# A change to a kernel

A Trainium2 kernel in Tile for eight cores. Each change is traced through the code before it is run; then its result is given, and at the end why.

## The inputs

From the reference program:

~~~python
D_MODEL = 2048
BATCH = 1
SEQ = 256
DEPTH = 1
N_META = 16
HEAD_DIM = 64
MIX_WIDTH = D_MODEL
RWKV_WIDTH = MIX_WIDTH // 2
SB_WIDTH = MIX_WIDTH - RWKV_WIDTH
RWKV_HEADS = RWKV_WIDTH // HEAD_DIM
SB_HEADS = SB_WIDTH // HEAD_DIM
DECAY_LORA = 64
ICLR_LORA = 64
GATE_LORA = 160
RWKV_COLS = 3 * RWKV_WIDTH + DECAY_LORA + ICLR_LORA + GATE_LORA
SB_COLS = 3 * SB_WIDTH
IN_COLS = RWKV_COLS + SB_COLS
D_FF = ((8 * D_MODEL // 3 + 255) // 256) * 256
CONV_WIDTH = 3
SB_BLOCK = 128
DEEPNORM_ALPHA = (2.0 * DEPTH) ** 0.25
DEEPNORM_BETA = (8.0 * DEPTH) ** -0.25
LN_EPS = 1e-5
GN_EPS = 64e-5
RMS_EPS = 1e-6
kernel_name = "hymba_rwkv7_stickbreak_deepnorm_convffn"
_first_inputs = setup_float32
_narrow_inputs = setup_float32
~~~

The reference program's inputs, by name, type and shape, before any split over the cores:

~~~text
x: bfloat16 [1, 256, 2048]
meta_tokens: bfloat16 [16, 2048]
emb_ln_g: bfloat16 [2048]
emb_ln_b: bfloat16 [2048]
w_in: bfloat16 [1, 2048, 6432]
rwkv_mu: bfloat16 [1, 3360]
rwkv_w0: bfloat16 [1, 1024]
rwkv_w2: bfloat16 [1, 64, 1024]
rwkv_a0: bfloat16 [1, 1024]
rwkv_a2: bfloat16 [1, 64, 1024]
rwkv_g2: bfloat16 [1, 160, 1024]
rwkv_k_k: bfloat16 [1, 1024]
rwkv_k_a: bfloat16 [1, 1024]
rwkv_r_k: bfloat16 [1, 16, 64]
rwkv_gn_g: bfloat16 [1, 1024]
rwkv_gn_b: bfloat16 [1, 1024]
sb_norm_g: bfloat16 [1, 1024]
w_out: bfloat16 [1, 2048, 2048]
ln1_g: bfloat16 [1, 2048]
ln1_b: bfloat16 [1, 2048]
ffn_w_up: bfloat16 [1, 2048, 11264]
ffn_conv_w: bfloat16 [1, 3, 5632]
ffn_conv_b: bfloat16 [1, 5632]
ffn_w_down: bfloat16 [1, 5632, 2048]
ln2_g: bfloat16 [1, 2048]
ln2_b: bfloat16 [1, 2048]
~~~

## The kernel

This version passes the check below. Parts that the changes do not touch are left out, as marked.

~~~python
import math
import ml_dtypes
import numpy as np
import concourse.bass as bass
import concourse.tile as tile
from concourse import mybir
AF = mybir.ActivationFunctionType
OP = mybir.AluOpType
BF = mybir.dt.bfloat16
F32 = mybir.dt.float32
GR = [list(range(8))]
T = 272
T0 = 14
N1 = T - T0
ALPHA = 2.0 ** 0.25
LAM = math.exp(-0.5)
CH = [(0, 96), (96, 192), (192, 272)]
D_FF = 5632
FF = 704
def input_shard_spec():
    A = ("core_a", "core_b", "hbm")
    return {
        "rwkv_w0": (None, A), "rwkv_a0": (None, A), "rwkv_k_k": (None, A), "rwkv_k_a": (None, A),
        "rwkv_gn_g": (None, A), "rwkv_gn_b": (None, A), "sb_norm_g": (None, A),
        "rwkv_w2": (None, None, A), "rwkv_a2": (None, None, A), "rwkv_g2": (None, None, A),
        "rwkv_r_k": (None, A, None), "w_out": (None, None, A),
        "ffn_conv_w": (None, None, A), "ffn_conv_b": (None, A), "ffn_w_down": (None, A, None),
    }
class _Consts:
    def __init__(self):
        self.cols, self.off, self.n = [], {}, 0
    def add(self, name, a):
        b = np.zeros((128, a.shape[1]), np.float32)
        b[: a.shape[0]] = a
        self.off[name] = (self.n, a.shape[1])
        self.cols.append(b)
        self.n += a.shape[1]
    def table(self):
        return np.concatenate(self.cols, axis=1)
def _consts():
# ... lines 41 to 67 left out
    return c, f
def kernel(tc, ins, outs):
    _kernel(tc, ins, outs)
def _kernel(tc, ins, outs, dbg=None):
    nc = tc.nc
    V, S, G, P = nc.vector, nc.scalar, nc.gpsimd, nc.tensor
# ... lines 74 to 77 left out
    with tc.sbuf_pool(name="sb", bufs=1) as pool, tc.psum_pool(name="ps", bufs=1) as pp, tc.manual_schedule():
        def sb(name, shape, dt=BF, tag=None, bufs=None):
            if tag is None:
                return pool.tile(shape, dt, name=name)
            return pool.tile(shape, dt, name=name, tag=tag, bufs=bufs)
        def ps(shape=(128, 512), dt=F32, tag="ps"):
            return pp.tile(list(shape), dt, name=tag, tag=tag, bufs={"ps": 4, "pz": 2, "pj": 2}[tag])
        def dump(name, ap):
            if dbg is not None and name in dbg:
                nc.sync.dma_start(out=dbg[name][:], in_=ap)
        pid = nc.sync.partition_id()
# ... lines 89 to 95 left out
        rA, rB, rC, rD = sb("rA", [32, 128]), sb("rB", [32, 128]), sb("rC", [64, 128]), sb("rD", [32, 128])
# ... lines 97 to 99 left out
        CF = sb("cf", [128, cf.n], F32)
# ... lines 101 to 105 left out
        W = {}
        Wall = sb("Wall", [128, 6, 16, 128], tag="big", bufs=1)
        CB = sb("cb", [128, cb.n])
        def loadw(n, o):
            W[n] = Wall[:, len(W)]
            nc.sync.dma_start(out=W[n], in_=w_in[:, bass.ds(pid * 128 + o, 128)].rearrange("(k p) n -> p k n", p=128))
        C = lambda n: CB[0:96 if n[0] in "ml" else 128, cb.off[n][0]: cb.off[n][0] + cb.off[n][1]]
        Cf = lambda n: CF[:, cf.off[n][0]: cf.off[n][0] + cf.off[n][1]]
        idt = sb("idt", [128, 128])
        ident = idt[:]
        G.memset(ident, 1.0)
        G.affine_select(ident, ident, [[1, 128]], OP.is_equal, 0.0, base=0, channel_multiplier=-1)
        V.memset(rB[:], 0.0)
        V.memset(rC[:], 0.0)
        V.memset(rD[:], 0.0)
        eps = sb("eps", [128, 5], F32)
        V.memset(eps[:, 0:1], 1e-5)
        V.memset(eps[:, 1:2], 64e-5)
        V.memset(eps[:, 2:3], 1e-6)
        V.memset(eps[:, 4:5], 40.0)
        V.memset(eps[:, 3:4], 8 * math.log(2.0))
        mu = ins["rwkv_mu"]
        w2a2 = sb("w2a2", [128, 128])
        G.dma_start(out=rB[0:3, :], in_=mu[0, 0:3072].rearrange("(k c) -> k c", c=1024)[:, bass.ds(pidg * 128, 128)])
        G.dma_start(out=rB[3:5, :], in_=mu[0, 3072:3328].rearrange("(k p) -> k p", p=128))
        for r, n in ((5, "rwkv_w0"), (6, "rwkv_a0"), (7, "rwkv_k_k"), (8, "rwkv_k_a")):
            G.dma_start(out=rB[r:r + 1, :], in_=ins[n][0:1, :])
        G.dma_start(out=rB[9:10, 0:32], in_=mu[0:1, 3328:3360])
        G.dma_start(out=w2a2[0:64, :], in_=ins["rwkv_w2"][0])
        G.dma_start(out=w2a2[64:128, :], in_=ins["rwkv_a2"][0])
        nc.sync.dma_start(out=CB[:], in_=tab[:, :])
        G.memset(Wall[0:1, 0, 0, 0:1], 0.0)
        loadw("k", 1024)
        loadw("r", 0)
        loadw("v", 2048)
        loadw("sq", 3360)
        loadw("sk", 4384)
        loadw("sv", 5408)
        nc.sync.dma_start(out=rD[0:1, :], in_=ins["rwkv_r_k"][0:1, :, :].rearrange("a h d -> a (h d)"))
        for r, n in ((1, "rwkv_gn_g"), (2, "rwkv_gn_b"), (3, "sb_norm_g")):
            nc.sync.dma_start(out=rD[r:r + 1, :], in_=ins[n][0:1, :])
        g2 = sb("g2", [128, 2, 128])
        nc.sync.dma_start(out=g2[:, 0, :], in_=ins["rwkv_g2"][0, 0:128, :])
        nc.sync.dma_start(out=g2[0:32, 1, :], in_=ins["rwkv_g2"][0, 128:160, :])
        wo = sb("wo", [128, 16, 256])
        nc.sync.dma_start(out=wo[:], in_=ins["w_out"][0].rearrange("(k p) n -> p k n", p=128))
        wu = sb("wu", [128, 16, 1408])
        w_up = ins["ffn_w_up"][0]
        nc.sync.dma_start(out=wu[:, :, 0:704], in_=w_up[:, bass.ds(pid * FF, FF)].rearrange("(k p) n -> p k n", p=128))
        nc.sync.dma_start(out=wu[:, :, 768:1408], in_=w_up[:, bass.ds(pid * FF + D_FF, 640)].rearrange("(k p) n -> p k n", p=128))
        nc.sync.dma_start(out=wu[:, :, 704:768], in_=w_up[:, bass.ds(pid * FF + D_FF + 640, 64)].rearrange("(k p) n -> p k n", p=128))
        nc.sync.dma_start(out=rC[0:16, :], in_=ins["ln1_g"][0, :].rearrange("(k p) -> k p", p=128))
        nc.sync.dma_start(out=rC[16:32, :], in_=ins["ln1_b"][0, :].rearrange("(k p) -> k p", p=128))
        for i in range(3):
            nc.sync.dma_start(out=rC[32 + 6 * i: 37 + 6 * i, :], in_=ins["ffn_conv_w"][0, i, 0:640].rearrange("(k p) -> k p", p=128))
            nc.sync.dma_start(out=rC[37 + 6 * i: 38 + 6 * i, 0:64], in_=ins["ffn_conv_w"][0, i:i + 1, 640:704])
        nc.sync.dma_start(out=rC[50:55, :], in_=ins["ffn_conv_b"][0, 0:640].rearrange("(k p) -> k p", p=128))
        nc.sync.dma_start(out=rC[55:56, 0:64], in_=ins["ffn_conv_b"][0:1, 640:704])
        nc.sync.dma_start(out=rC[56:58, :], in_=ins["ln1_g"][0, bass.ds(pid * 256, 256)].rearrange("(k p) -> k p", p=128))
        st = sb("st", [128, 9, 6], F32)
        mv = sb("mv", [128, 3, 2], F32)
        rstd = sb("rstd", [128, 3], F32)
        nmr = sb("nmr", [128, 3], F32)
        def rs_nm(i):
            S.activation(rstd[:, i:i + 1], mv[:, i, 1:2], AF.Ln, bias=eps[:, 0:1])
            S.activation(rstd[:, i:i + 1], rstd[:, i:i + 1], AF.Exp, scale=-0.5)
        def nrm(i, *aps):
            V.scalar_tensor_tensor(nmr[:, i:i + 1], mv[:, i, 0:1], -1.0, rstd[:, i:i + 1], OP.mult, OP.mult)
            for ap in aps:
                V.tensor_scalar(ap, ap, rstd[:, i:i + 1], nmr[:, i:i + 1], OP.mult, OP.add)
        hTf = sb("hT", [128, 16, T + 2], tag="hT", bufs=1)
        hT = hTf[:, :, 2:T + 2]
        TP = 288
        cs = sb("cs", [128, 3, 97], F32)
        sg = sb("sg", [128, TP], F32)
        km, rm = sb("km", [128, TP], F32), sb("rm", [128, TP], F32)
        rn, aa = sb("rn", [128, TP], F32, "q1", 1), sb("aa", [128, TP], F32)
        vm = sb("vm", [128, TP])
        for t_ in (sg, km, rm, rn, aa, vm):
            G.memset(t_[:, T:TP], 0.0)
        V.memset(cs[:, :, 0:1], 0.0)
        wm = ps(tag="pj")
        for i in range(12):
            P.matmul(wm[:], lhsT=ident, rhs=x0[:, 512 * (i % 4):512 * (i % 4) + 512], start=True, stop=True)
        for c in range(4):
            V.bn_stats(st[:, c, :], x0[:, 512 * c:512 * c + 512])
        V.bn_aggr(mv[:, 0, :], st[:, 0:4, :])
        rs_nm(0)
        junk = hTf[:].rearrange("p k t -> p (k t)")[:, 0:1024]
        ac = sb("ac", [128, 2], F32)
        S.activation(junk, x1[:, 1024:2048], AF.Identity, scale=1.0 / 2048, accum_out=ac[:, 0:1])
        S.activation(junk, x1[:, 1024:2048], AF.Square, scale=2048.0 ** -0.5, accum_out=ac[:, 1:2])
        for c in range(2):
            V.bn_stats(st[:, 4 + c, :], x1[:, 512 * c:512 * c + 512])
        G.memset(hTf[:, :, 0:2], 0.0)
        V.bn_aggr(mv[:, 1, :], st[:, 4:6, :])
        V.bn_stats(st[:, 8, :], xm[:])
# ... lines 203 to 206 left out
        mp = ps(tag="pj")
        P.matmul(mp[:, 0:2], lhsT=Cf("avg8"), rhs=me[:], start=True, stop=True)
        rp = ps([128, 1024], BF, "pz")
# ... lines 210 to 218 left out
        KT = ((0, 3), (3, 6), (6, 9), (9, 13), (13, 16))
        pts = []
        for i, (k0, k1) in enumerate(KT):
            pt = ps([128, 4, 256], BF, "ps" if i < 4 else "pj")
# ... lines 223 to 225 left out
        wm = ps(tag="pz")
# ... lines 227 to 241 left out
        pm = ps([128, 1024], BF, "pz")
# ... lines 243 to 260 left out
        dump("hT", hT[:])
        rp2 = ps([128, 1024], BF, "pj")
        P.transpose(rp2[:, 0:32], rB[:], ident[0:32, 0:32])
        colB = sb("colB", [128, 32], F32)
        V.tensor_copy(colB[:], rp2[:, 0:32])
# ... lines 266 to 268 left out
        V.tensor_scalar(omm[:, 6:7], colB[:, 8:9], -1.0, 1.0, OP.mult, OP.add)
        colD = sb("colD", [128, 32], F32)
        colC = sb("colC", [128, 64], F32)
        def allgather(dst, src, pat="R p f -> S p R f"):
            with tc.collective(replica_groups=GR, shared_outs=[dst], sems=1) as cc:
                (r,) = cc.sems
                inc = cc.remote_dma_broadcast_einops(dst, src, remote_sem=r, repeat=pat)
                cc.wait_inc(r, inc, acquire=[dst])
        def proj(a, w, lo, n, ks=range(16)):
            for k in ks:
                P.matmul(a[0:n, 0:T], lhsT=w[:, k, lo:lo + n], rhs=hT[:, k, :], start=k == 0, stop=k == 15)
            return a
        def mixa(t, a, i, n, eng):
            if eng == "act":
                S.activation(t[0:n, 0:T], a[0:n, 0:T], AF.Identity, scale=omm[0:n, i:i + 1])
            else:
                V.tensor_scalar(t[0:n, 0:T], a[0:n, 0:T], omm[0:n, i:i + 1], None, OP.mult)
        def mixb(t, a, i, n, o=None):
            o = t if o is None else o
            m = colB[0:n, i:i + 1] if i < 5 else colD[0:n, 4:5]
            V.scalar_tensor_tensor(o[0:n, 1:T], a[0:n, 0:T - 1], m, t[0:n, 1:T], OP.mult, OP.add)
        yrw = sb("yrw", [128, N1])
        ysb = sb("ysb", [128, N1])
        gg = sb("gg", [128, T])
        qT, kT = sb("qT", [128, T]), sb("kT", [128, T])
        vt = sb("vt", [128, 3, 128])
        VK = (0, 128, 144)
        def projs():
            for n, dst in (("sq", qT), ("sk", kT)):
                a = ps(tag="pj")
                for j in range(0, 16, 4):
                    proj(a, W[n], 0, 128, range(j, j + 4))
                    yield
                if n == "sq":
                    S.mul(dst[:], a[:, 0:T], 0.125)
                else:
                    S.copy(dst[:], a[:, 0:T])
            for i in range(3):
                a = ps(tag="pj")
                for j in range(0, 16, 8):
                    for k in range(j, j + 8):
                        P.matmul(a[:, 0:128], lhsT=hT[:, k, VK[i]:VK[i] + 128], rhs=W["sv"][:, k, :], start=k == 0, stop=k == 15)
                    yield
                S.copy(vt[:, i, :], a[:, 0:128])
            a = ps(tag="pj")
            P.matmul(a[:, 0:T], lhsT=g2[:, 0, :], rhs=LG[:, :, 0, :], start=True, stop=False)
            P.matmul(a[:, 0:T], lhsT=g2[0:32, 1, :], rhs=LG[0:32, :, 1, :], start=False, stop=True)
            yield
            S.copy(gg[:], a[:, 0:T])
            state["gg"] = True
        def attn():
            HD = (slice(0, 64), slice(64, 128))
            z, e, s0, A0 = [], [], [], []
            W1 = T + 160
            def scores(d, st):
                a = ps(tag="pz")
                P.matmul(a[:, 0:T], lhsT=kT[d, 0:128], rhs=qT[d, :], start=True, stop=False)
                P.matmul(a[:, T:T + 144], lhsT=kT[d, 128:256], rhs=qT[d, 128:T], start=False, stop=False)
                P.matmul(a[:, T + 144:W1], lhsT=kT[d, 144:272], rhs=qT[d, 256:T], start=False, stop=st)
                return a
            def mask(t):
                for o in (0, T):
                    G.affine_select(t[:, o:o + 128], t[:, o:o + 128], [[1, 128]], OP.is_gt, 0.0, base=0, channel_multiplier=-1)
                l = t[:, T + 144:W1]
                G.affine_select(l, l, [[1, 16]], OP.is_gt, 0.0, base=112, channel_multiplier=-1)
                G.affine_select(l, l, [[0, 16]], OP.is_ge, 0.0, base=-112, channel_multiplier=1)
            for h in range(2):
                z.append(scores(HD[h], True))
                e.append(sb("e%d" % h, [128, W1], F32, "fgt", 2))
                s0.append(sb("s0%d" % h, [128, W1], BF, "fsv", 2))
                A0.append(sb("a0%d" % h, [128, W1], BF, "fsl", 2))
            yield
            for h in range(2):
                S.activation(e[h][:], z[h][:, 0:W1], AF.Relu, scale=-1.0, bias=eps[:, 4:5])
                yield
                S.activation(e[h][:], e[h][:], AF.Exp, scale=-1.0, bias=eps[:, 4:5])
                yield
                S.activation(e[h][:], e[h][:], AF.Ln, bias=1.0)
                yield
            for h in range(2):
                V.tensor_tensor(s0[h][:], z[h][:, 0:W1], e[h][:], OP.max)
                yield
                mask(s0[h])
            yield
            Z = []
            for h in range(2):
                a = scores(HD[h], False)
                s1, s2 = s0[h][:, T:T + 144], s0[h][:, T + 144:W1]
                P.matmul(a[:, 0:T], lhsT=C("ntri"), rhs=s0[h][:, 0:T], start=False, stop=False)
                P.matmul(a[:, 128:T], lhsT=C("nones"), rhs=s1, start=False, stop=False)
                P.matmul(a[:, 256:T], lhsT=C("nones"), rhs=s2, start=False, stop=False)
                P.matmul(a[:, T:W1], lhsT=C("ntri"), rhs=s0[h][:, T:W1], start=False, stop=False)
                P.matmul(a[:, T + 128:T + 144], lhsT=C("nones"), rhs=s2, start=False, stop=True)
                Z.append(a)
                yield
            for h in range(2):
                S.activation(A0[h][:], Z[h][:, 0:W1], AF.Exp)
                yield
                mask(A0[h])
            yield
            po = ps(tag="pz")
            for h in range(2):
                d = HD[h]
                P.matmul(po[d, 0:T], lhsT=vt[:, 0, d], rhs=A0[h][:, 0:T], start=True, stop=False)
                P.matmul(po[d, 128:T], lhsT=vt[:, 1, d], rhs=A0[h][:, T:T + 144], start=False, stop=False)
                P.matmul(po[d, 256:T], lhsT=vt[:, 2, d], rhs=A0[h][:, T + 144:W1], start=False, stop=True)
                yield
            osq = sb("osq", [128, T])
            S.activation(osq[:], po[:, 0:T], AF.Square)
            yield
            pv = ps(tag="pj")
            P.matmul(pv[:, 0:T], lhsT=C("blk64"), rhs=osq[:], start=True, stop=True)
            yield
            ors = sb("ors", [128, T], F32)
            S.activation(ors[:], pv[:, 0:T], AF.Ln, bias=eps[:, 2:3])
            S.activation(ors[:], ors[:], AF.Exp, scale=-0.5)
            yield
            V.scalar_tensor_tensor(ysb[:], po[:, T0:T], colD[:, 3:4], ors[:, T0:T], OP.mult, OP.mult)
            dump("ysb", ysb[:])
        state = {}
        sproj, sattn = projs(), attn()
        def pump(which="ab"):
            if "a" in which:
                next(sproj, None)
            if "b" in which:
                next(sattn, None)
        l1 = sb("l1", [128, T], F32, "q2", 1)
        a1 = proj(ps(), wl, 0, 128)
        hO = sb("hO", [128, 16, 35])
        G.tensor_copy(hO[:], hTf[:, :, bass.ds(pidg * 34 + 1, 35)])
        mixa(l1, a1, 3, 128, "act")
        mixb(l1, a1, 3, 128)
        pg = ps(tag="pj")
        lo_ = sb("lo", [128, 2, 34], F32)
        lgo = sb("lgo", [128, 2, 34])
        G.memset(lgo[:, 1, :], 0.0)
        GN = ((128, 128), (256, 32))
        for j, (o, n) in enumerate(GN):
            for k in range(16):
                P.matmul(pg[0:n, 35 * j:35 * j + 35], lhsT=wl[:, k, o:o + n], rhs=hO[:, k, :], start=k == 0, stop=k == 15)
# ... lines 409 to 417 left out
        px = ps(tag="pz")
        P.matmul(px[:, 0:T], lhsT=w2a2[0:64, :], rhs=la[0:64, :], start=True, stop=True)
        S.activation(sg[:, 0:T], px[:, 0:T], AF.Sigmoid, bias=colB[:, 5:6])
        pa = ps(tag="pz")
# ... lines 422 to 429 left out
        mixa(km, ak, 1, 128, "dve")
        mixb(km, ak, 1, 128)
        ksq = sb("ksq", [128, T])
        S.activation(ksq[:], km[:, 0:T], AF.Square, scale=colB[:, 7:8])
        ar = proj(ps(), W["r"], 0, 128, range(13))
        pk = ps(tag="pz")
        P.matmul(pk[:, 0:T], lhsT=C("blk"), rhs=ksq[:], start=True, stop=True)
        proj(ar, W["r"], 0, 128, range(13, 16))
        E = sb("E", [128, 3, 97], F32)
        Ei = sb("Ei", [128, 3, 96], F32)
        S.activation(Ei[:], cs[:, :, 1:97], AF.Exp, scale=LAM)
        S.activation(E[:], cs[:], AF.Exp, scale=-LAM)
        V.tensor_scalar(rn[:, 0:T], pk[:, 0:T], 1e-24, 65536.0, OP.max, OP.mult)
        t1 = sb("t1", [128, TP], F32)
        G.tensor_scalar(t1[:], aa[:], colB[:, 8:9], omm[:, 6:7], OP.mult, OP.add)
        kp = sb("kp", [128, TP], F32)
        G.tensor_tensor(kp[:], km[:], t1[:], OP.mult)
        S.activation(rn[:, 0:T], rn[:, 0:T], AF.Ln)
        S.activation(rn[:, 0:T], rn[:, 0:T], AF.Exp, scale=-0.5, bias=eps[:, 3:4])
        mixa(rm, ar, 0, 128, "act")
        r3 = lambda ap: ap.rearrange("p (c t) -> p c t", c=3)
        G.tensor_tensor(r3(aa[:]), r3(aa[:]), Ei[:], OP.mult)
        kE, kA = sb("kE", [128, TP], F32), sb("kA", [128, TP], F32)
        KR = sb("KR", [128, 2, TP])
        BK = sb("BK", [128, 2, TP])
# ... lines 455 to 457 left out
        V.tensor_tensor(BK[:, 0, :], kA[:], rn[:], OP.mult)
        G.tensor_tensor(r3(BK[:, 1, :]), r3(kp[:]), Ei[:], OP.mult)
        LG = sb("LG", [128, 8, 2, 34])
        allgather(LG[:].rearrange("p r a t -> p r (a t)"), lgo[:].rearrange("p a t -> p (a t)"))
        av_ = proj(ps(), W["v"], 0, 128)
        vm32 = sb("vm32", [128, T], F32)
        mixa(vm32, av_, 2, 128, "act")
        rk = sb("rk", [128, T])
        rkw = sb("rkw", [128, 128])
        pump("a")
        pump("a")
        NH = 96
        CS = [(0, 96), (96, 192), (192, 288)]
        GA, XN, XT, NI, TK, RH = [], [], [], [], [], []
        for c, (a, b) in enumerate(CS):
            nx = sb("nx%d" % c, [96, 2, 2, 96])
            xt_ = sb("xt%d" % c, [96, 2, 96])
            for h in range(2):
                d = slice(64 * h, 64 * h + 64)
                pq = ps()
                P.matmul(pq[0:96, 0:96], lhsT=BK[d, 0, a:b], rhs=KR[d, 0, a:b], start=True, stop=True)
                P.matmul(pq[0:96, 96:192], lhsT=KR[d, 0, a:b], rhs=BK[d, 0, a:b], start=True, stop=True)
                V.tensor_tensor(nx[:, h].rearrange("p s t -> p (s t)"), pq[0:96, 0:192], C("m2"), OP.mult)
            nf = nx[:].rearrange("p h s t -> p (h s) t")
            if c == 0:
                V.tensor_tensor(nf, nf, C("id4")[0:96].rearrange("p (s t) -> p s t", s=4), OP.add)
            else:
                G.affine_select(nf, nf, [[0, 4], [1, 96]], OP.not_equal, 1.0, base=0, channel_multiplier=-1)
            NI.append(nx[:, :, 0, :]); XN.append(nx[:, :, 1, :]); XT.append(xt_[:])
            if c == 1:
                pd = ps([128, 1024], BF, "pz")
                P.transpose(pd[:, 0:32], rD[:], ident[0:32, 0:32])
                S.copy(colD[:], pd[:, 0:32])
            if c != 1:
                V.tensor_tensor(xt_[:], nx[:, :, 0, :], C("lv1t").unsqueeze(1).broadcast_to([96, 2, 96]), OP.mult)
            if c == 1:
                mixb(vm32, av_, 2, 128, vm)
                G.tensor_copy(vm[:, 0:1], vm32[:, 0:1])
                V.tensor_tensor(xt_[:], nx[:, :, 0, :], C("lv1t").unsqueeze(1).broadcast_to([96, 2, 96]), OP.mult)
            pump("a")
            pump("a")
        def gram2(c):
            a, b = CS[c]
            ga = sb("ga%d" % c, [96, 2, 3, 96])
            for h in range(2):
                d = slice(64 * h, 64 * h + 64)
                pq = ps()
                P.matmul(pq[0:96, 0:96], lhsT=BK[d, 0, a:b], rhs=KR[d, 1, a:b], start=True, stop=True)
                P.matmul(pq[0:96, 96:288], lhsT=BK[d, 1, a:b], rhs=KR[d, :, a:b], start=True, stop=True)
                V.tensor_tensor(ga[:, h].rearrange("p s t -> p (s t)"), pq[0:96, 0:288], C("m3"), OP.mult)
            GA.append(ga)
            pq = ps()
            for h in range(2):
                d = slice(64 * h, 64 * h + 64)
                P.matmul(pq[0:96, d], lhsT=ga[:, h, 1, :], rhs=TK[c][:, 0, d], start=True, stop=True)
            rh = sb("rh%d" % c, [96, 128])
            S.copy(rh[:], pq[0:96, 0:128])
            RH.append(rh)
        def toks(c):
            a, b = CS[c]
            pt = ps()
            nt = 4 if c else 3
            for i, (x, w) in enumerate(((vm[:], C("cen")), (BK[:, 0, :], ident), (BK[:, 1, :], ident), (KR[:, 0, :], ident))[:nt]):
                P.matmul(pt[0:96, 128 * i:128 * i + 128], lhsT=x[:, a:b], rhs=w, start=True, stop=True)
            tk = sb("tk%d" % c, [96, nt, 128])
            S.copy(tk[:].rearrange("p a b -> p (a b)"), pt[0:96, 0:128 * nt])
            TK.append(tk)
        for li, m in enumerate((2, 4, 8, 16, 32, 64)):
            PB = []
            for c in range(3):
                pq = ps()
                for h in range(2):
                    P.matmul(pq[0:96, h * 96:h * 96 + 96], lhsT=NI[c][:, h, :], rhs=XN[c][:, h, :], start=True, stop=True)
                pbt = sb("pb%d_%d" % (m, c), [96, 2, 96], BF, "pb%d" % c, 2)
                V.tensor_tensor(pbt[:], pq[0:96, 0:192].rearrange("p (h t) -> p h t", h=2), C("lv%d" % m).unsqueeze(1).broadcast_to([96, 2, 96]), OP.mult)
                PB.append(pbt)
            if li == 0:
                mixb(rm, ar, 0, 128)
                V.tensor_tensor(r3(KR[:, 1, :]), r3(rm[:]), E[:, :, 1:97], OP.mult)
                G.tensor_tensor(rk[:], rm[:, 0:T], kp[:, 0:T], OP.mult)
                G.tensor_scalar(rkw[:], C("blk"), colD[:, 0:1], None, OP.mult)
            pump("a")
            for c in range(3):
                pbt = PB[c]
                pr = ps()
                if m < 64:
                    for h in range(2):
                        P.matmul(pr[0:96, h * 192:h * 192 + 96], lhsT=XT[c][:, h, :], rhs=pbt[:, h, :], start=True, stop=True)
                        P.matmul(pr[0:96, h * 192 + 96:h * 192 + 192], lhsT=pbt[:, h, :], rhs=XT[c][:, h, :], start=True, stop=True)
                    xn_ = sb("x%d_%d" % (m, c), [96, 2, 2, 96], BF, "xl%d" % c, 2)
                    (S.copy if c != 1 else V.tensor_copy)(xn_[:].rearrange("p h z t -> p (h z t)"), pr[0:96, 0:384])
                    XN[c], XT[c] = xn_[:, :, 0, :], xn_[:, :, 1, :]
                else:
                    for h in range(2):
                        P.matmul(pr[0:96, h * 96:h * 96 + 96], lhsT=pbt[:, h, :], rhs=XT[c][:, h, :], start=True, stop=True)
                    xn_ = sb("x%d_%d" % (m, c), [96, 2, 96])
                    (S.copy if c != 1 else V.tensor_copy)(xn_[:].rearrange("p h t -> p (h t)"), pr[0:96, 0:192])
                    XT[c] = xn_[:]
            pump("b")
            if li < 3:
                toks(li)
            if 2 <= li < 5:
                gram2(li - 2)
            if li < 2:
                pump("a")
            pump("b")
            if li >= 2:
                pump("b")
        py = ps(tag="pz")
        bon = sb("bon", [128, T], F32)
        ysq = sb("ysq", [128, T])
        grs = sb("grs", [128, T], F32, "q2", 1)
        gt = sb("gt", [128, T], F32, "q3", 1)
        HS = (slice(0, 64), slice(64, 128))
        def outs_(c, u, S_):
            a, b = CS[c]
            for h, d in enumerate(HS):
                P.matmul(py[d, a:b], lhsT=TK[c][:, 0, d], rhs=GA[c][:, h, 2, :], start=True, stop=False)
                P.matmul(py[d, a:b], lhsT=u[:, d], rhs=GA[c][:, h, 0, :], start=False, stop=c == 0)
            if c:
                P.matmul(py[:, a:b], lhsT=S_[:], rhs=KR[:, 1, a:b], start=False, stop=True)
        def bonus():
            pb = ps(tag="pj")
            P.matmul(pb[:, 0:T], lhsT=rkw[:], rhs=rk[:], start=True, stop=True)
            V.tensor_tensor(bon[:], pb[:, 0:T], vm[:, 0:T], OP.mult)
            G.tensor_scalar(bon[:], bon[:], colD[:, 2:3], None, OP.add)
            G.tensor_tensor(bon[:], bon[:], gg[:], OP.mult)
        def gnorm(a, b):
            S.activation(ysq[:, a:b], py[:, a:b], AF.Square)
            V.scalar_tensor_tensor(gt[:, a:b], py[:, a:b], colD[:, 1:2], gg[:, a:b], OP.mult, OP.mult)
            yield
            pv = ps(tag="pj")
            P.matmul(pv[:, 0:b - a], lhsT=C("blk64"), rhs=ysq[:, a:b], start=True, stop=True)
            S.activation(grs[:, a:b], pv[:, 0:b - a], AF.Ln, bias=eps[:, 1:2])
            S.activation(grs[:, a:b], grs[:, a:b], AF.Exp, scale=-0.5)
            yield
            lo = max(a, T0)
            V.tensor_tensor(gt[:, lo:b], gt[:, lo:b], grs[:, lo:b], OP.mult)
            V.tensor_tensor(yrw[:, lo - T0:b - T0], gt[:, lo:b], bon[:, lo:b], OP.add)
        def wmat(c):
            pw = ps()
            for h, d in enumerate(HS):
                P.matmul(pw[d, 0:96], lhsT=TK[c][:, 3, d], rhs=XT[c][:, h, :], start=True, stop=True)
            wt = sb("wt%d" % c, [128, 96])
            S.copy(wt[:], pw[:, 0:96])
            return wt
        def upre(c):
            pu = ps()
            for h, d in enumerate(HS):
                P.matmul(pu[0:96, d], lhsT=XT[c][:, h, :], rhs=RH[c][:, d], start=h == 0, stop=c == 0 and h == 1)
            return pu
        def ufin(c, pu):
            u = sb("u%d" % c, [96, 128])
            V.tensor_scalar(u[:], pu[0:96, 0:128], -1.0, None, OP.mult)
            return u
        def spre(c, S_):
            pS = ps()
            P.matmul(pS[:, 0:128], lhsT=TK[c][:, 2, :], rhs=TK[c][:, 0, :], start=True, stop=False)
            if S_ is not None:
                P.matmul(pS[:, 0:128], lhsT=ident, rhs=S_[:], start=False, stop=False)
            return pS
        def sfin(c, pS, u):
            P.matmul(pS[:, 0:128], lhsT=TK[c][:, 1, :], rhs=u[:], start=False, stop=True)
            s2 = sb("S%d" % c, [128, 128])
            V.scalar_tensor_tensor(s2[:], pS[:, 0:128], E[:, c, 96:97], C("blk"), OP.mult, OP.mult)
            return s2
        pu0 = upre(0)
        u0 = ufin(0, pu0)
        pS0 = spre(0, None)
        w1 = wmat(1)
        pu1 = upre(1)
        S0 = sfin(0, pS0, u0)
        w2 = wmat(2)
        pump("ab")
        while "gg" not in state:
            pump("a")
        P.matmul(pu1[0:96, 0:128], lhsT=w1[:], rhs=S0[:], start=False, stop=True)
        u1 = ufin(1, pu1)
        bonus()
        pu2 = upre(2)
        pS1 = spre(1, S0)
        outs_(0, u0, None)
        pump("b")
        S1 = sfin(1, pS1, u1)
        outs_(1, u1, S0)
        gnA = gnorm(0, 192)
        next(gnA)
        P.matmul(pu2[0:96, 0:128], lhsT=w2[:], rhs=S1[:], start=False, stop=True)
        u2 = ufin(2, pu2)
        pump("b")
        next(gnA)
        outs_(2, u2, S1)
        gnB = gnorm(192, T)
        next(gnB)
        next(gnA, None)
        next(gnB)
        next(gnB, None)
        for _ in range(40):
            pump("ab")
        dump("yrw", yrw[:])
        ES = sb("ES", [128, 2, 8, N1], tag="es", bufs=1)
        esb, erw = ES[:, 0], ES[:, 1]
        NA = 192 - T0
        def gather(pairs):
            with tc.collective(replica_groups=GR, shared_outs=[d for d, _, _ in pairs], sems=len(pairs)) as cc:
                incs = [cc.remote_dma_broadcast_einops(d, x, remote_sem=r, repeat=pat) for r, (d, x, pat) in zip(cc.sems, pairs)]
                for r, i, (d, _, _) in zip(cc.sems, incs, pairs):
                    cc.wait_inc(r, i, acquire=[d])
        PAT = "R p f -> S p R f"
        gather([(esb, ysb[:], PAT), (erw[:, :, 0:NA], yrw[:, 0:NA], PAT), (erw[:, :, NA:N1], yrw[:, NA:N1], PAT)])
        pc_ = ps([128, 1024], BF, "pj")
        P.transpose(pc_[:, 0:64], rC[:], ident[0:64, 0:64])
        V.tensor_copy(colC[:], pc_[:, 0:64])
        U = sb("U", [128, 8, 2, N1 + 2], tag="wl", bufs=1)
        G.tensor_copy(U[:, :, :, N1:N1 + 1], colC[:, 0:16].rearrange("p (r m) -> p r m", m=2).unsqueeze(3))
        G.tensor_copy(U[:, :, :, N1 + 1:N1 + 2], colC[:, 16:32].rearrange("p (r m) -> p r m", m=2).unsqueeze(3))
        ub, uq, ug = sb("ub", [128, 2, N1]), sb("uq", [128, 2, N1]), sb("ug", [128, 2, N1])
        hown = sb("hown", [128, 2, N1])
        V.tensor_copy(hown[:], hTf[:, bass.ds(pidv * 2, 2), T0 + 2:T + 2])
        onesb = sb("onesb", [128, 128])
        V.memset(onesb[:], 1.0)
        wm = ps(tag="pj")
        for i in range(9):
            P.matmul(wm[:], lhsT=ident, rhs=hTf[:].rearrange("p k t -> p (k t)")[:, 0:512], start=True, stop=True)
        wa = [ps(), ps()]
        for m in range(2):
            for k in range(8, 16):
                P.matmul(wa[m][:, 0:N1], lhsT=wo[:, k, 128 * m:128 * m + 128], rhs=esb[:, k - 8, :], start=k == 8, stop=False)
        for m in range(2):
            for k in range(8):
                P.matmul(wa[m][:, 0:NA], lhsT=wo[:, k, 128 * m:128 * m + 128], rhs=erw[:, k, 0:NA], start=False, stop=False)
        for m in range(2):
            for k in range(8):
# ... lines 691 to 694 left out
        strow = sb("strow", [1, 2, 2 * N1])
        for i, t in enumerate((ub, uq)):
            a = ps()
            for m in range(2):
                P.matmul(a[0:1, 0:N1], lhsT=onesb[:, 0:1], rhs=t[:, m, :], start=m == 0, stop=m == 1)
            S.copy(strow[:, 0, i * N1:(i + 1) * N1], a[0:1, 0:N1])
            V.tensor_tensor(strow[:, 1, i * N1:(i + 1) * N1], a[0:1, 0:N1], strow[:, 0, i * N1:(i + 1) * N1], OP.subtract)
        S8 = sb("S8", [8, 4 * N1])
        gather([(U[:, :, 0, 0:N1], ug[:, 0, :], PAT), (U[:, :, 1, 0:N1], ug[:, 1, :], PAT), (S8[:], strow[:].rearrange("p a f -> p (a f)"), "R p f -> S (R p) f")])
        wd = sb("wd", [128, 6, 2048], tag="big", bufs=1)
        G.memset(wd[0:1, 0, 0:1], 0.0)
        nc.sync.dma_start(out=wd[:, 0:5, :], in_=ins["ffn_w_down"][0, 0:640, :].rearrange("(k p) n -> p k n", p=128))
        nc.sync.dma_start(out=wd[0:64, 5, :], in_=ins["ffn_w_down"][0, 640:704, :])
        bc = {}
        for n in ("ln1_g", "ln1_b", "ln2_g", "ln2_b"):
            bc[n] = sb("bc_" + n, [128, 512])
            for g in range(4):
                nc.sync.dma_start(out=bc[n][32 * g:32 * g + 32, :], in_=ins[n][0:1, 512 * g:512 * g + 512].broadcast_to([32, 512]))
        S8v = S8[:].rearrange("p (a i f) -> p a i f", a=2, i=2)
        mean, rs1, mr1 = sb("mean", [128, T], F32, "q5", 1)[:, 0:N1], sb("rs1", [128, T], F32, "q6", 1)[:, 0:N1], sb("mr1", [128, T], F32, "q7", 1)[:, 0:N1]
        def stats1():
            p1, p2 = ps(tag="pj"), ps(tag="pj")
            for i, p_ in enumerate((p1, p2)):
                for z in range(2):
                    P.matmul(p_[:, 0:N1], lhsT=onesb[0:8, :], rhs=S8v[:, z, i, :], start=z == 0, stop=z == 1)
            S.mul(mean[:], p1[:, 0:N1], 1.0 / 2048)
            S.activation(mr1[:], mean[:], AF.Square)
            V.scalar_tensor_tensor(rs1[:], p2[:, 0:N1], 1.0 / 2048, mr1[:], OP.mult, OP.subtract)
# ... lines 723 to 730 left out
        def own():
            G.tensor_copy(uo[:], U[:].rearrange("p r m f -> p (r m) f")[:, :, bass.ds(pidg * 32 + 2, 32)])
            for g in range(4):
                G.tensor_copy(ro[:, 0, g, :], rs1[0:1, bass.ds(pidg * 32 + 2, 32)])
                G.tensor_copy(ro[:, 1, g, :], mr1[0:1, bass.ds(pidg * 32 + 2, 32)])
        def residual():
            pr = ps(tag="pz")
# ... lines 738 to 742 left out
            pr = ps(tag="pz")
# ... lines 744 to 759 left out
        def up(lo):
            a = ps(tag=rot.pop(0))
            for k in list(range(0, 16, 2)) + list(range(1, 16, 2)):
                P.matmul(a[:, 0:N1 + 2], lhsT=wu[:, k, lo:lo + 128], rhs=Uk[:, k, :], start=k == 0, stop=k == 15)
            return a
        TS = (5, 0, 1, 2, 3, 4)
# ... lines 766 to 769 left out
        def finish(t, n, vt_, sl_, pv_, vo):
            V.scalar_tensor_tensor(act[0:n, t, :], vt_, pv_[vo, N1 + 1:N1 + 2], sl_, OP.subtract, OP.mult)
# ... lines 772 to 805 left out
        PA = sb("PA", [128, 4, 2, 512], tag="hT", bufs=1)
        RE = sb("RE", [128, 4, 2, 512], tag="es", bufs=1)
        KD = (5, 0, 1, 2, 3, 4)
        dn = {}
        def down(j, t, ks):
            if (j, t) not in dn:
                dn[j, t] = ps()
            for k in ks:
                n = 64 if k == 5 else 128
                P.matmul(dn[j, t][:], lhsT=av[0:n, k, t], rhs=wv[0:n, k, j], start=k == 5, stop=k == 4)
        def fold(j):
            rd = ps(tag="pz")
            for g in range(4):
                for t in range(2):
                    P.matmul(rd[32 * g:32 * g + 32, 0:128], lhsT=sel[:, t, :], rhs=RE[:, j, t, 128 * g:128 * g + 128], start=t == 0, stop=t == 1)
            V.tensor_tensor(ss[:, 128 * j:128 * j + 128], rd[:, 0:128], res[:, 128 * j:128 * j + 128], OP.add)
            V.bn_stats(st2[:, j, :], ss[:, 128 * j:128 * j + 128])
# ... lines 823 to 832 left out
            incs = [cc.remote_dma_broadcast_einops(RE[:, j], PA[:, j], remote_sem=cc.sems[j], rearrange="R (S i) t c -> S (R i) t c", sizes={"S": 8, "i": 16}) for j in range(4)]
# ... lines 834 to 849 left out
        FIN = sb("fin", [128, 2, 8, 256], tag="xf", bufs=1)
# ... lines 851 to 865 left out
~~~

## The check

Each version is built for the chip and then run in the instruction-level simulator with its race detector on. The run must end, and the outputs must be finite and agree with the reference within bounds. A version can fail by a data race, a semaphore race, a deadlock, NaN or inf, wrong values, a read of memory that it has not written, or a refusal by the build. The simulator fills memory that was never written with NaN and refuses most reads of bytes that still belong to an earlier tile. Tile gives a tile its slot at its first write; tiles of one tag take their slots in the order in which the code first writes them, while other ready work may be reordered; a deadlock over slots is found when the kernel is built. The race detector takes semaphore waits and drains, with what follows from them, as order. Queue order serves between TensorE's matmuls and transposes, except in the row-tile case below; on another engine it does not order a compute instruction's write after an earlier compute instruction's read, whatever the distance. It also counts as data races, when nothing orders them, two engines on one PSUM bank and 32-partition quadrant, reads included; two matmuls from different row tiles of one tiling mode into one bank and quadrant; and two Pool instructions in which different Q7 cores both read or both write the same 16 partitions, the cores being counted from each operand's start partition. A wait on an engine's compute instruction covers its earlier compute instructions. Most reads of SBUF or PSUM bytes last written under another tensor's name are refused, padding included.

## Change 1, to the kernel above

~~~diff
--- before.py
+++ after.py
@@ -149,11 +149,6 @@
         nc.sync.dma_start(out=g2[0:32, 1, :], in_=ins["rwkv_g2"][0, 128:160, :])
         wo = sb("wo", [128, 16, 256])
         nc.sync.dma_start(out=wo[:], in_=ins["w_out"][0].rearrange("(k p) n -> p k n", p=128))
-        wu = sb("wu", [128, 16, 1408])
-        w_up = ins["ffn_w_up"][0]
-        nc.sync.dma_start(out=wu[:, :, 0:704], in_=w_up[:, bass.ds(pid * FF, FF)].rearrange("(k p) n -> p k n", p=128))
-        nc.sync.dma_start(out=wu[:, :, 768:1408], in_=w_up[:, bass.ds(pid * FF + D_FF, 640)].rearrange("(k p) n -> p k n", p=128))
-        nc.sync.dma_start(out=wu[:, :, 704:768], in_=w_up[:, bass.ds(pid * FF + D_FF + 640, 64)].rearrange("(k p) n -> p k n", p=128))
         nc.sync.dma_start(out=rC[0:16, :], in_=ins["ln1_g"][0, :].rearrange("(k p) -> k p", p=128))
         nc.sync.dma_start(out=rC[16:32, :], in_=ins["ln1_b"][0, :].rearrange("(k p) -> k p", p=128))
         for i in range(3):
@@ -162,6 +157,11 @@
         nc.sync.dma_start(out=rC[50:55, :], in_=ins["ffn_conv_b"][0, 0:640].rearrange("(k p) -> k p", p=128))
         nc.sync.dma_start(out=rC[55:56, 0:64], in_=ins["ffn_conv_b"][0:1, 640:704])
         nc.sync.dma_start(out=rC[56:58, :], in_=ins["ln1_g"][0, bass.ds(pid * 256, 256)].rearrange("(k p) -> k p", p=128))
+        wu = sb("wu", [128, 16, 1408])
+        w_up = ins["ffn_w_up"][0]
+        nc.sync.dma_start(out=wu[:, :, 0:704], in_=w_up[:, bass.ds(pid * FF, FF)].rearrange("(k p) n -> p k n", p=128))
+        nc.sync.dma_start(out=wu[:, :, 768:1408], in_=w_up[:, bass.ds(pid * FF + D_FF, 640)].rearrange("(k p) n -> p k n", p=128))
+        nc.sync.dma_start(out=wu[:, :, 704:768], in_=w_up[:, bass.ds(pid * FF + D_FF + 640, 64)].rearrange("(k p) n -> p k n", p=128))
         st = sb("st", [128, 9, 6], F32)
         mv = sb("mv", [128, 3, 2], F32)
         rstd = sb("rstd", [128, 3], F32)
@@ -338,17 +338,26 @@
                 s0.append(sb("s0%d" % h, [128, W1], BF, "fsv", 2))
                 A0.append(sb("a0%d" % h, [128, W1], BF, "fsl", 2))
             yield
-            for h in range(2):
+            def relu(h):
                 S.activation(e[h][:], z[h][:, 0:W1], AF.Relu, scale=-1.0, bias=eps[:, 4:5])
-                yield
-                S.activation(e[h][:], e[h][:], AF.Exp, scale=-1.0, bias=eps[:, 4:5])
-                yield
-                S.activation(e[h][:], e[h][:], AF.Ln, bias=1.0)
-                yield
-            for h in range(2):
+            def smax(h):
                 V.tensor_tensor(s0[h][:], z[h][:, 0:W1], e[h][:], OP.max)
-                yield
                 mask(s0[h])
+            relu(0)
+            yield
+            S.activation(e[0][:], e[0][:], AF.Exp, scale=-1.0, bias=eps[:, 4:5])
+            yield
+            S.activation(e[0][:], e[0][:], AF.Ln, bias=1.0)
+            yield
+            relu(1)
+            yield
+            S.activation(e[1][:], e[1][:], AF.Exp, scale=-1.0, bias=eps[:, 4:5])
+            yield
+            smax(0)
+            yield
+            S.activation(e[1][:], e[1][:], AF.Ln, bias=1.0)
+            yield
+            smax(1)
             yield
             Z = []
             for h in range(2):
@@ -361,11 +370,10 @@
                 P.matmul(a[:, T + 128:T + 144], lhsT=C("nones"), rhs=s2, start=False, stop=True)
                 Z.append(a)
                 yield
-            for h in range(2):
                 S.activation(A0[h][:], Z[h][:, 0:W1], AF.Exp)
                 yield
                 mask(A0[h])
-            yield
+                yield
             po = ps(tag="pz")
             for h in range(2):
                 d = HD[h]
@@ -464,38 +472,51 @@
         mixa(vm32, av_, 2, 128, "act")
         rk = sb("rk", [128, T])
         rkw = sb("rkw", [128, 128])
-        pump("a")
-        pump("a")
         NH = 96
         CS = [(0, 96), (96, 192), (192, 288)]
         GA, XN, XT, NI, TK, RH = [], [], [], [], [], []
-        for c, (a, b) in enumerate(CS):
-            nx = sb("nx%d" % c, [96, 2, 2, 96])
-            xt_ = sb("xt%d" % c, [96, 2, 96])
+        NX, XT0, PQ = [], [], []
+        def g1mm(c, tag):
+            a, b = CS[c]
+            NX.append(sb("nx%d" % c, [96, 2, 2, 96]))
+            XT0.append(sb("xt%d" % c, [96, 2, 96]))
+            PQ.append([])
             for h in range(2):
                 d = slice(64 * h, 64 * h + 64)
-                pq = ps()
+                pq = ps(tag=tag)
                 P.matmul(pq[0:96, 0:96], lhsT=BK[d, 0, a:b], rhs=KR[d, 0, a:b], start=True, stop=True)
                 P.matmul(pq[0:96, 96:192], lhsT=KR[d, 0, a:b], rhs=BK[d, 0, a:b], start=True, stop=True)
-                V.tensor_tensor(nx[:, h].rearrange("p s t -> p (s t)"), pq[0:96, 0:192], C("m2"), OP.mult)
+                PQ[c].append(pq)
+        def g1mask(c):
+            nx = NX[c]
+            for h in range(2):
+                V.tensor_tensor(nx[:, h].rearrange("p s t -> p (s t)"), PQ[c][h][0:96, 0:192], C("m2"), OP.mult)
             nf = nx[:].rearrange("p h s t -> p (h s) t")
             if c == 0:
                 V.tensor_tensor(nf, nf, C("id4")[0:96].rearrange("p (s t) -> p s t", s=4), OP.add)
             else:
                 G.affine_select(nf, nf, [[0, 4], [1, 96]], OP.not_equal, 1.0, base=0, channel_multiplier=-1)
-            NI.append(nx[:, :, 0, :]); XN.append(nx[:, :, 1, :]); XT.append(xt_[:])
-            if c == 1:
-                pd = ps([128, 1024], BF, "pz")
-                P.transpose(pd[:, 0:32], rD[:], ident[0:32, 0:32])
-                S.copy(colD[:], pd[:, 0:32])
-            if c != 1:
-                V.tensor_tensor(xt_[:], nx[:, :, 0, :], C("lv1t").unsqueeze(1).broadcast_to([96, 2, 96]), OP.mult)
-            if c == 1:
-                mixb(vm32, av_, 2, 128, vm)
-                G.tensor_copy(vm[:, 0:1], vm32[:, 0:1])
-                V.tensor_tensor(xt_[:], nx[:, :, 0, :], C("lv1t").unsqueeze(1).broadcast_to([96, 2, 96]), OP.mult)
+            NI.append(nx[:, :, 0, :]); XN.append(nx[:, :, 1, :]); XT.append(XT0[c][:])
+        def g1xt(c):
+            V.tensor_tensor(XT0[c][:], NX[c][:, :, 0, :], C("lv1t").unsqueeze(1).broadcast_to([96, 2, 96]), OP.mult)
+        g1mm(0, "pz")
+        g1mm(1, "ps")
+        g1mask(0)
+        for i in range(4):
             pump("a")
-            pump("a")
+        g1xt(0)
+        g1mask(1)
+        mixb(rm, ar, 0, 128)
+        mixb(vm32, av_, 2, 128, vm)
+        G.tensor_copy(vm[:, 0:1], vm32[:, 0:1])
+        g1mm(2, "ps")
+        g1mask(2)
+        pd = ps([128, 1024], BF, "pz")
+        P.transpose(pd[:, 0:32], rD[:], ident[0:32, 0:32])
+        S.copy(colD[:], pd[:, 0:32])
+        pump("a")
+        pump("a")
+        g1xt(1)
         def gram2(c):
             a, b = CS[c]
             ga = sb("ga%d" % c, [96, 2, 3, 96])
@@ -506,10 +527,11 @@
                 P.matmul(pq[0:96, 96:288], lhsT=BK[d, 1, a:b], rhs=KR[d, :, a:b], start=True, stop=True)
                 V.tensor_tensor(ga[:, h].rearrange("p s t -> p (s t)"), pq[0:96, 0:288], C("m3"), OP.mult)
             GA.append(ga)
+        def rhv(c):
             pq = ps()
             for h in range(2):
                 d = slice(64 * h, 64 * h + 64)
-                P.matmul(pq[0:96, d], lhsT=ga[:, h, 1, :], rhs=TK[c][:, 0, d], start=True, stop=True)
+                P.matmul(pq[0:96, d], lhsT=GA[c][:, h, 1, :], rhs=TK[c][:, 0, d], start=True, stop=True)
             rh = sb("rh%d" % c, [96, 128])
             S.copy(rh[:], pq[0:96, 0:128])
             RH.append(rh)
@@ -531,21 +553,31 @@
                 pbt = sb("pb%d_%d" % (m, c), [96, 2, 96], BF, "pb%d" % c, 2)
                 V.tensor_tensor(pbt[:], pq[0:96, 0:192].rearrange("p (h t) -> p h t", h=2), C("lv%d" % m).unsqueeze(1).broadcast_to([96, 2, 96]), OP.mult)
                 PB.append(pbt)
+                if li == 0 and c == 1:
+                    g1xt(2)
             if li == 0:
-                mixb(rm, ar, 0, 128)
                 V.tensor_tensor(r3(KR[:, 1, :]), r3(rm[:]), E[:, :, 1:97], OP.mult)
                 G.tensor_tensor(rk[:], rm[:, 0:T], kp[:, 0:T], OP.mult)
                 G.tensor_scalar(rkw[:], C("blk"), colD[:, 0:1], None, OP.mult)
             pump("a")
+            if li == 0:
+                pump("a")
+            if li >= 1 and li != 4:
+                pump("b")
+            if li >= 3:
+                pump("b")
+            if li >= 3:
+                rhv(li - 3)
             for c in range(3):
                 pbt = PB[c]
                 pr = ps()
+                ev = V.tensor_copy if c == 1 and li < 2 else S.copy
                 if m < 64:
                     for h in range(2):
                         P.matmul(pr[0:96, h * 192:h * 192 + 96], lhsT=XT[c][:, h, :], rhs=pbt[:, h, :], start=True, stop=True)
                         P.matmul(pr[0:96, h * 192 + 96:h * 192 + 192], lhsT=pbt[:, h, :], rhs=XT[c][:, h, :], start=True, stop=True)
                     xn_ = sb("x%d_%d" % (m, c), [96, 2, 2, 96], BF, "xl%d" % c, 2)
-                    (S.copy if c != 1 else V.tensor_copy)(xn_[:].rearrange("p h z t -> p (h z t)"), pr[0:96, 0:384])
+                    ev(xn_[:].rearrange("p h z t -> p (h z t)"), pr[0:96, 0:384])
                     XN[c], XT[c] = xn_[:, :, 0, :], xn_[:, :, 1, :]
                 else:
                     for h in range(2):
@@ -553,16 +585,11 @@
                     xn_ = sb("x%d_%d" % (m, c), [96, 2, 96])
                     (S.copy if c != 1 else V.tensor_copy)(xn_[:].rearrange("p h t -> p (h t)"), pr[0:96, 0:192])
                     XT[c] = xn_[:]
-            pump("b")
             if li < 3:
                 toks(li)
             if 2 <= li < 5:
                 gram2(li - 2)
-            if li < 2:
-                pump("a")
             pump("b")
-            if li >= 2:
-                pump("b")
         py = ps(tag="pz")
         bon = sb("bon", [128, T], F32)
         ysq = sb("ysq", [128, T])
@@ -628,24 +655,27 @@
         pu1 = upre(1)
         S0 = sfin(0, pS0, u0)
         w2 = wmat(2)
-        pump("ab")
-        while "gg" not in state:
-            pump("a")
+        pump("a")
+        pump("a")
+        pump("b")
         P.matmul(pu1[0:96, 0:128], lhsT=w1[:], rhs=S0[:], start=False, stop=True)
         u1 = ufin(1, pu1)
         bonus()
         pu2 = upre(2)
         pS1 = spre(1, S0)
+        pump("b")
         outs_(0, u0, None)
+        S1 = sfin(1, pS1, u1)
         pump("b")
-        S1 = sfin(1, pS1, u1)
         outs_(1, u1, S0)
         gnA = gnorm(0, 192)
         next(gnA)
+        pump("b")
         P.matmul(pu2[0:96, 0:128], lhsT=w2[:], rhs=S1[:], start=False, stop=True)
         u2 = ufin(2, pu2)
         pump("b")
         next(gnA)
+        pump("b")
         outs_(2, u2, S1)
         gnB = gnorm(192, T)
         next(gnB)
@@ -654,6 +684,9 @@
         next(gnB, None)
         for _ in range(40):
             pump("ab")
+        wm = ps(tag="pj")
+        for i in range(9):
+            P.matmul(wm[:], lhsT=ident, rhs=hTf[:].rearrange("p k t -> p (k t)")[:, 0:512], start=True, stop=True)
         dump("yrw", yrw[:])
         ES = sb("ES", [128, 2, 8, N1], tag="es", bufs=1)
         esb, erw = ES[:, 0], ES[:, 1]
@@ -676,9 +709,6 @@
         V.tensor_copy(hown[:], hTf[:, bass.ds(pidv * 2, 2), T0 + 2:T + 2])
         onesb = sb("onesb", [128, 128])
         V.memset(onesb[:], 1.0)
-        wm = ps(tag="pj")
-        for i in range(9):
-            P.matmul(wm[:], lhsT=ident, rhs=hTf[:].rearrange("p k t -> p (k t)")[:, 0:512], start=True, stop=True)
         wa = [ps(), ps()]
         for m in range(2):
             for k in range(8, 16):
~~~

### Trace

1. The diff in order.
 - The `wu` tile and its three loads move below the `rC` loads, on the same queue.
 - `attn` splits relu/exp/ln/max into `relu` and `smax` steps; tiles `e`, `s0`, tag `pz`.
 - The `Z` loop now also holds exp and mask, with two more yields per head.
 - The c loop becomes `g1mm`, `g1mask`, `g1xt`; c=0 uses tag `pz`, the others `ps`. Two `pump("a")` go before it, four come after `g1mask(0)`, two before `g1xt(1)`.
 - `mixb(rm, ar, ...)` moves up; `pd` and `colD` move after `g1mask(2)`.
 - `gram2` loses its second half to `rhv`.
 - The li loop gets new pumps, `g1xt(2)`, `rhv(li - 3)` and `ev`.
 - The tail replaces `pump("ab")` and `while "gg" not in state` with two `pump("a")` and a `pump("b")`, plus further `pump("b")`.
 - `wm` (tag `pj`) moves before the gather.

2. `wu`: the same bytes and names are written by the same queue, and its reader `up` comes far later. The move alters only load order. Closed.

3. PSUM slots of tag `ps` (4). In printed order `a1`, `ak` (its line is left out), `ar`, `av_`, then the two tiles of `g1mm(1,"ps")` reuse the slots of `a1` and `ak`, whose readers precede. `g1mm(2,"ps")` then needs two slots, out of those of `g1mm(1,"ps")`, `ar` and `av_`. Their last readers are `g1mask(1)`, `mixb(rm, ar, 0, 128)` and `mixb(vm32, av_, 2, 128, vm)`, all written before `g1mm(2,"ps")`. No cycle arises.

4. Tag `pz` (2) in the first part: `g1mm(0,"pz")` takes both slots after `pa` and `pk`. `g1mask(0)` reads both, so `pd` and later the scores can follow. The two heads use row tiles 0:64 and 64:128, but each has its own `pq`, so row tiles do not share a bank.

5. `g1xt(2)` runs inside li=0 after c=1. The first loop reads `NI` and `XN` only; `XT[2]` is first read in the second loop. `rhv(0)`, `rhv(1)`, `rhv(2)` run at li 3, 4, 5; `gram2(0)` to `gram2(2)` at li 2, 3, 4, and `toks` at li 0 to 2. Each input exists in time.

6. `mixb(rm, ar, 0, 128)` uses `colB`, not `colD`. `colD` is first read by `rkw` at li=0, after `S.copy(colD[:], pd[:, 0:32])`. Both hold.

7. `attn` by nexts: 1 scores; 2 to 4 relu, exp, ln of head 0; 5, 6 relu, exp of head 1; 7 `smax(0)`; 8 ln; 9 `smax(1)`; 10 Z0; 11 exp; 12 mask; 13 Z1; 14 exp; 15 mask; 16, 17 `po`; 18 `osq`; 19 `pv`; 20 `ors`; 21 `ysb`. Each Z is read by the exp of its own head before `po`.

8. Pumps of b in the li loop: li=0 gives 1 (at the end), li=1 gives 2 (3), li=2 gives 2 (5), li=3 gives 3 (8), li=4 gives 2 (10), li=5 gives 3 (13). The tail gives 14 before `u1`, 15 before `outs_(0)`, 16 after `sfin(1)`. So `py` is first written after both Z tiles have had their exp (11, 14), and `po` at 16 takes the other `pz` slot. That ordering is free of a slot cycle.

9. Does each consumer of `projs` come after its producer? The yields: four for `sq`, four for `sk`, two for each of three `vt` parts, one for `gg`: 15. `S.mul(dst[:], a[:, 0:T], 0.125)` for `qT` runs in next 5, `S.copy(dst[:], a[:, 0:T])` for `kT` in next 9, `S.copy(vt[:, 2])` in next 15, `S.copy(gg[:], a[:, 0:T])` in next 16.

10. Count before the change from printed calls: 2 before the c loop, 6 within it, 1 in li=0 before the first `pump("b")`. That is 9, exactly what `kT` needs. By the loop's end it is 16, exactly `gg`; `pump("ab")` and the `while` follow as a guard.

11. Count after: 4 after `g1mask(0)`, 2 before `g1xt(1)`, 1 from the kept `pump("a")` at li=0 and 1 from `if li == 0: pump("a")`. That is 8. The closing `pump("b")` of li=0 is the first next of `attn`. It emits `P.matmul(a[:, 0:T], lhsT=kT[d, 0:128], rhs=qT[d, :], ...)`. Next 8 of `projs` only ended the last `sk` matmuls at its yield; the copy into `kT` comes in next 9, the `pump("a")` of li=1. No other printed line writes `kT`, and its tag is its own. The read thus stands before the first write, and the later copy would be ordered as a write after that read.

12. The same shortage at the end: li=1 to 5 add 5 (13), the tail adds 2 (15). `bonus()` then does `G.tensor_tensor(bon[:], bon[:], gg[:], OP.mult)`, while the copy into `gg` waits for next 16 in the `for _ in range(40)` loop. The removed `while "gg" not in state` was what would have closed this. The gate's `pj` tile would also stay unread while `pb` and `pv` of `gnA` ask for `pj` slots, which could block the build.

13. Could another pump restore the count? Lines 409 to 417, 422 to 429 and 455 to 457 lie after the definition of `pump` and are left out; one `pump("a")` there would make the counts exactly 9 and 16. No printed line shows it.

14. `wm` before the gather: it reads `hTf` and `ident`, both written; `PA` takes tag `hT` later. The `pj` rotation only swaps `wm` and `pc_`. Harmless.

15. Weighing: slots, masks, `rhv` and row tiles hold. By the printed pumps `kT` is read one next too early at li=0, on every schedule, and `gg` likewise later. The first met is the unwritten `kT`. The forecast is a read of never-written memory, with real doubt because a single unprinted pump would make every count exact and the version pass.

Verdict before the run: it reads memory that it has not written, or goes out of bounds (chance of passing: 45 in 100).

### Result

The version deadlocked.

~~~text
concourse.bass_interp.DeadlockException: Deadlock detected!
Tile pj_1062 (needed by I-1063, InstMatmult from kernel.py::617) is waiting for a slot of tag 'pj' (without tag= or offset=, a tile's tag is its name) of pool 'ps' (bufs=2); all of that tag's slots are held by pj_1051, pj_999.
If the tiles on a line above must be live at the same time, raise bufs= for their tag or give some of them another tag.
Core 0, ins I-1064, InstActivation from kernel.py::618 deadlocked waiting for instruction I-1063, InstMatmult from kernel.py::617 to complete in instruction I-1064
Core 0, ins I-1065, InstActivation from kernel.py::619 deadlocked waiting for instruction I-1064, InstActivation from kernel.py::618 to complete in instruction I-1065
Core 0, ins I-1066, InstTensorTensor from kernel.py::622 deadlocked waiting for instruction I-1065, InstActivation from kernel.py::619 to complete in instruction I-1066
Core 0, ins I-1067, InstTensorTensor from kernel.py::623 deadlocked waiting for instruction I-1066, InstTensorTensor from kernel.py::622 to complete in instruction I-1067
Core 0, ins I-1068, InstTensorCopy from kernel.py::317 deadlocked waiting for instruction I-1065, InstActivation from kernel.py::619 to start in instruction I-1068
Core 0, ins I-1070, InstActivation from kernel.py::391 deadlocked waiting for instruction I-1068, InstTensorCopy from kernel.py::317 to start in instruction I-1070
Core 0, ins I-1071, InstActivation from kernel.py::392 deadlocked waiting for instruction I-1070, InstActivation from kernel.py::391 to complete in instruction I-1071
Core 0, ins I-1072, InstTensorScalarPtr from kernel.py::394 deadlocked waiting for instruction I-1071, InstActivation from kernel.py::392 to complete in instruction I-1072
Core 0, ins I-1072, InstTensorScalarPtr from kernel.py::394 deadlocked waiting for instruction I-1067, InstTensorTensor from kernel.py::623 to start in instruction I-1072
Core 0, ins I-1074, InstMatmult from kernels/tile_own_7953a6c743
~~~

## Trying a fix

Step 12 found this: pj_999 is the gate's tile, whose copy is I-1068 (line 317). pj_1051 is `attn`'s `pv`, read by I-1070, and I-1063 is `gnB`'s matmul. A repair must supply one `projs` next before `attn` starts, which also cures step 11.

~~~diff
--- before.py
+++ after.py
@@ -503,5 +503,5 @@
         g1mm(1, "ps")
         g1mask(0)
-        for i in range(4):
+        for i in range(5):
             pump("a")
         g1xt(0)
~~~

The counts become 9 before the first `attn` next, so `kT` is written, and 16 before `bonus()`, so `gg` is written and the gate's slot freed. At `gnB`'s matmul only `attn`'s `pv` then holds a `pj` slot. `projs` takes no `pz` or `ps` slot, so those rotations stay. What remains is a second fault in the reordered Vector and Pool work that the deadlock hid; the printed lines show none. Chance of passing: 87 in 100.

The patched version passed the check.

The run confirms that the deadlock is gone and that nothing which the check finds remains; the patched version was not run on a chip. The patch cures the fault and gives up no part of the change. "A repair must supply one `projs` next before `attn` starts" is too strong for the deadlock alone: an extra `pump("a")` in the tail before `bonus()` would free the gate's slot, but leave `kT` read too early. A third `pump("a")` in li=0 would also give 9; no run tested it.

## Why change 1 failed

Tag `pj` has `bufs=2`, from `ps()`, and a slot is freed only when the last reader of its tile, where it has one, has been emitted and run. Under `tc.manual_schedule()`, a generator stopped at a `yield` between the write and the read keeps the slot as long as the read stands behind waiting work on its engine. Before the change the sixteenth `pump("a")`, in li=5, had already freed the gate tile, and `while "gg" not in state` stood behind it as a guard.

On a chip. The build stops while the instructions are being ordered, so no program exists and nothing reaches a chip.

The trace in hindsight. Step 8 stopped at `pump("b")` 16 and never counted the tail to 19, where `pv = ps(tag="pj")` is taken with its reader one next further on. Step 12 saw the gate tile held but left it at "could block the build", naming `pb` and the `pv` of `gnA`. Those two share the other slot in turn; then `attn`'s `pv` takes it and keeps it, and the `pv` of `gnB` finds none.

Step 14 holds for the moved `wm`, but no step listed the holders of `pj` in the tail. Step 15 was false in saying that slots hold, and it ranked an unwritten read, which the check reports only once the built program runs, above a slot cycle that stops the build.

Steps 11 and 12 look right about `kT` and `gg` being read before they are written, but no run shows it. In the patched version the `kT` copy falls in next 9, before the first next of `attn`, and the `gg` copy in next 16, before `bonus()`. Step 13's doubt goes too: the `gg` copy in the final loop fits 15 nexts before it, with no unseen pump.

To carry over. When pumps of a generator are recounted or a drain loop is removed, list at each new tile of a tag which earlier tiles of it still lack their last reader, and compare with `bufs`. A slot cycle stops the build before an unwritten read that only the simulator finds can show.
